# A change to a kernel

A Trainium2 kernel in Tile. Each change is traced through the code before it is run; then its result is given, and at the end why.

## The inputs

From the reference program:

~~~python
D_MODEL = 1024
BATCH = 1
SEQ = 1024
DEPTH = 2
DEC_BATCH = 8
DEC_SEQ = 4
PAST_LEN = 8192
PAGE_SIZE = 128
N_EVEN = (DEPTH + 1) // 2
N_ODD = DEPTH // 2
A_WIDTH = D_MODEL // 2
A_GROUP = 16
A_GROUPS = A_WIDTH // A_GROUP
A_STATE = 64
S5_MIN_STEP = 1e-3
S5_MAX_STEP = 1e-1
B_WIDTH = D_MODEL // 2
B_EXPAND = 128
B_HEADS = B_WIDTH // B_EXPAND
B_KDIM = B_EXPAND
B_VDIM = B_WIDTH // B_HEADS
B_CHUNK = 16
EVEN_SPLITS = tuple(int(s) for s in np.cumsum([A_WIDTH, A_WIDTH, B_WIDTH, B_WIDTH, B_WIDTH]))
EVEN_IN = 2 * A_WIDTH + 4 * B_WIDTH
C_HEAD = 64
C_HEADS = D_MODEL // C_HEAD
C_DECAY_LORA = max(32, int(round(1.8 * D_MODEL ** 0.5 / 32)) * 32)
C_AAA_LORA = max(32, int(round(1.8 * D_MODEL ** 0.5 / 32)) * 32)
C_MV_LORA = max(32, int(round(1.3 * D_MODEL ** 0.5 / 32)) * 32)
C_GATE_LORA = max(32, int(round(0.6 * D_MODEL ** 0.8 / 32)) * 32)
C_VRES_LAYERS = max(N_ODD - 1, 0)
DECAY_SCALE = math.exp(-0.5)
RMS_EPS = 1e-6
GN_EPS = 64e-5
~~~

The reference program's inputs, by name, type and shape:

~~~text
x_prompt: float32 [1, 1024, 1024]
x_sample: float32 [8, 4, 1024]
state_ssm_re: float32 [1, 8, 32, 64]
state_ssm_im: float32 [1, 8, 32, 64]
state_hgrn: float32 [1, 8, 4, 128, 128]
state_wkv: float32 [1, 8, 16, 64, 64]
state_shift: float32 [1, 8, 1024]
norm_w: float32 [2, 1024]
final_norm_w: float32 [1024]
even_w_in: float32 [1, 1024, 3072]
even_w_out: float32 [1, 1024, 1024]
ssm_lambda_re: float32 [1, 32, 64]
ssm_lambda_im: float32 [1, 32, 64]
ssm_log_step: float32 [1, 32]
ssm_b_re: float32 [1, 32, 64, 16]
ssm_b_im: float32 [1, 32, 64, 16]
ssm_c_re: float32 [1, 32, 16, 64]
ssm_c_im: float32 [1, 32, 16, 64]
ssm_d: float32 [1, 32, 16]
ssm_glu_w: float32 [1, 512, 512]
ssm_glu_b: float32 [1, 512]
hgrn_lower_bounds: float32 [1, 512]
hgrn_norm_w: float32 [1, 128]
rw_mix: float32 [1, 6, 1024]
rw_w_rkvz: float32 [1, 4, 1024, 1024]
rw_w0: float32 [1, 1024]
rw_w1: float32 [1, 1024, 64]
rw_w2: float32 [1, 64, 1024]
rw_a0: float32 [1, 1024]
rw_a1: float32 [1, 1024, 64]
rw_a2: float32 [1, 64, 1024]
rw_v0: float32 [0, 1024]
rw_v1: float32 [0, 1024, 32]
rw_v2: float32 [0, 32, 1024]
rw_g1: float32 [1, 1024, 160]
rw_g2: float32 [1, 160, 1024]
rw_k_k: float32 [1, 1024]
rw_k_a: float32 [1, 1024]
rw_r_k: float32 [1, 16, 64]
rw_ln_w: float32 [1, 1024]
rw_ln_b: float32 [1, 1024]
rw_w_o: float32 [1, 1024, 1024]
~~~

## The kernel

This version passes the check below. Parts that the changes do not touch are left out, as marked.

~~~python
import math
from contextlib import ExitStack, contextmanager
import concourse.bass as bass
import concourse.tile as tile
from concourse import mybir
from concourse.masks import make_identity
F32 = mybir.dt.float32
F32R = mybir.dt.float32r
U32 = mybir.dt.uint32
I32 = mybir.dt.int32
AF = mybir.ActivationFunctionType
ALU = mybir.AluOpType
# ... lines 13 to 17 left out
KT = D // 128
CH = 352
NCH = 3
UN = 2
# ... lines 22 to 27 left out
class Builder:
    def __init__(self, tc, I, O, dbg=None):
# ... lines 30 to 33 left out
        self.stagger, self.lead, self.rate, self.rate1 = 4, 4, 1.25, 2.0
# ... lines 35 to 52 left out
    def split(self, hi, lo, x, lo_pool=False):
        self.nc.scalar.activation(hi, x, AF.Copy)
        e = self.nc.gpsimd if lo_pool else self.nc.vector
        e.tensor_tensor(out=lo, in0=x, in1=hi.bitcast(F32), op=ALU.subtract)
    def weights(self, src, nk, m=128, name="w", q=None):
# ... lines 58 to 62 left out
        self.split(wh, wl, ws)
        return wh, wl
    def dense(self, w, xh, xl, out, m=128):
        wh, wl = w
        nk = len(xh)
        for c in range(NCH):
            c0 = c * CH
            ps = self.pp.tile([128, CH], F32, tag="d", name="dps", bufs=2)
            for k in range(nk):
                a, b = xh[k][:, c0:c0 + CH], xl[k][:, c0:c0 + CH]
# ... lines 73 to 75 left out
            with self.tc.high_priority():
# ... lines 77 to 103 left out
    def load_x(self, xp):
# ... lines 105 to 123 left out
        xh, xl = [], []
        for k in range(KT):
# ... lines 126 to 130 left out
            a = self.xx.tile([128, NT], F32R, tag="xh", name="xh", bufs=8)
            b = self.xx.tile([128, NT], F32R, tag="xl", name="xl", bufs=8)
            self.split(a, b, xn)
            xh.append(a)
            xl.append(b)
        return xh, xl
    def proj_in(self, xh, xl, order):
        nc = self.nc
        W = self.I["even_w_in"][0]
        for m in order:
# ... lines 141 to 149 left out
            self.dense(w, xh, xl, out)
# ... lines 151 to 165 left out
    def s5_params(self, keep, sp):
# ... lines 167 to 244 left out
        while k < 8:
# ... lines 246 to 282 left out
        for tr, ti, n in ((jr, ji, 16), (ir, ii, 8)):
# ... lines 284 to 288 left out
            while 2 * k < n:
# ... lines 290 to 308 left out
        for t, (x, y) in ((self.h0, ("re", "im")), (self.h0s, ("im", "re"))):
            for q in range(2):
                st = sp.tile([128, 128], F32, tag="st", name="st", bufs=2)
                for c, nm in ((0, x), (64, y)):
                    self.dma(st[:, c:c + 64], I[f"state_ssm_{nm}"][0, 4 * q:4 * q + 4].rearrange("b g p -> (b g) p"))
                ps = self.pp.tile([128, 128], F32, tag="x", name="hps", bufs=6)
                nc.tensor.transpose(ps, st, self.ident)
# ... lines 316 to 423 left out
    def s5_finish(self, sp):
# ... lines 425 to 427 left out
        ft = sp.tile([128, 128], F32, tag="st", name="st", bufs=2)
# ... lines 429 to 431 left out
        for q in range(2):
            ps = self.pp.tile([128, 128], F32, tag="x", name="fps", bufs=6)
            nc.tensor.transpose(ps, self.sfin[:, 4 * q:4 * q + 4, :].rearrange("p b g -> p (b g)"), self.ident)
            ft = sp.tile([128, 128], F32, tag="st", name="st", bufs=2)
# ... lines 436 to 601 left out
    def split_tiles(self, tiles):
        xh, xl = [], []
        for k, x in enumerate(tiles):
            a = self.xx.tile([128, NT], F32R, tag="xh", name="xh", bufs=8)
            b = self.xx.tile([128, NT], F32R, tag="xl", name="xl", bufs=8)
            self.split(a, b, x, lo_pool=k % 2 == 1)
            xh.append(a)
            xl.append(b)
        return xh, xl
# ... lines 611 to 631 left out
    def proj_out(self, sp, W, src, res, out_d, name):
# ... lines 633 to 638 left out
        xh, xl = self.split_tiles(cat)
        for m in range(KT):
# ... lines 641 to 643 left out
            self.dense(w, xh, xl, lambda ps, c0, n: V.tensor_tensor(
# ... lines 645 to 647 left out
    def l1_pools(self, st):
        P = lambda name, **kw: st.enter_context(self.tc.tile_pool(name=name, bufs=1, **kw))
        self.pp, self.wp, self.xx, self.ev = P("l1ps", space=PSUM), P("l1w"), P("l1x"), P("l1e")
        self.prep, self.ch = P("pre"), P("chn")
    def PS(self, *sh):
        return self.pp.tile([128, *sh], F32, tag="m", name="m", bufs=2)
    def weights2(self, src, nk, m=128, name="w"):
        with self.tc.high_priority():
            wh = self.wp.tile([128, nk, m], F32R, tag="wh", name=f"{name}h", bufs=2)
            wl = self.wp.tile([128, nk, m], F32R, tag="wl", name=f"{name}l", bufs=2)
            for k in range(0, nk, 4):
                ws = self.wp.tile([128, 4, m], F32, tag="ws", name=f"{name}s", bufs=2)
                if isinstance(src, tuple):
                    for i, x in enumerate(src):
# ... lines 662 to 664 left out
                self.split(wh[:, k:k + 4], wl[:, k:k + 4], ws)
        return wh, wl
    def stage(self, tag, *sh, dt=F32):
        return self.prep.tile([128, *sh], dt, tag=tag, name=tag, bufs=2 if tag in ("ek", "es", "ea", "er") else 1)
    def bank(self):
        return self.pp.tile([128, 512], F32, tag="d", name="dps", bufs=4)
    def dense2(self, w, xs, cuts, out, m=128):
        wh, wl = w
        ps = [self.bank() for _ in cuts]
        for k, (a, b) in enumerate(xs):
            for p, (c0, n) in zip(ps, cuts):
                for i, (u, v) in enumerate(((wh, a), (wh, b), (wl, a))):
                    self.nc.tensor.matmul(p[:m, :n], u[:, k, :], v[:, c0:c0 + n], start=k == 0 and i == 0,
                                          stop=k == len(xs) - 1 and i == 2)
        with self.tc.high_priority():
            for p, (c0, n) in zip(ps, cuts):
                out(p[:m, :n], c0, n)
    def norm1(self, hf):
# ... lines 683 to 703 left out
        for p0, q in cuts:
            ps = self.bank()
            nc.tensor.matmul(ps[:, :q], self.ones, acc[:, p0:p0 + q], start=True, stop=True)
            A.activation(rs[:, p0:p0 + q], ps[:, :q], AF.Sqrt, bias=self.eps, scale=1.0 / D)
        V.reciprocal(out=rs[:, :n], in_=rs[:, :n])
        for k, x in enumerate(self.xn):
# ... lines 710 to 717 left out
                G.tensor_copy(x[:, 0:1], self.edge[:, k:k + 1])
                G.tensor_copy(self.last[:, k, 0:1], x[:, 512:513])
                G.tensor_copy(self.last[:, k, 1:9].unsqueeze(2), smp[:, :, NS:NS + 1])
            else:
                G.memset(x[:, 0:1], 0.0)
                G.tensor_copy(self.edge[:, k:k + 1], x[:, 512:513])
            if "xn1" in self.dbg:
                self.nc.sync.dma_start(self.dbg["xn1"][k, :, c0:c0 + 512], x[:, 1:513])
        if hf:
            lo = self.stage("BK", KT, 128)
            for q in range(2):
                ps = self.PS(4, 128)
                for j in range(4):
                    nc.tensor.transpose(ps[:9, j], self.last[:, 4 * q + j], self.ident)
                self.evac(lo[:9, 4 * q:4 * q + 4], ps[:9], 512)
            lf = lo[:].rearrange("p k f -> p (k f)")
            self.dma(self.O["p_shift"][0], lf[0:1])
            self.dma(self.O["s_shift"][0], lf[1:9])
    def l1_constants(self, kp):
        nc, V = self.nc, self.nc.vector
        K = lambda name, *sh: kp.tile([128, *sh], F32, name=name)
        self.edge, self.last, self.sh = K("edge", KT), K("last", KT, 9), K("sh", KT, NB)
        self.omix = K("omix", 6 * KT)
        V.tensor_scalar(out=self.omix, in0=self.mix, scalar1=-1.0, scalar2=1.0, op0=ALU.mult, op1=ALU.add)
        sl = self.stage("BK", KT, 128)
        self.dma(sl[:8].rearrange("p k f -> p (k f)"), self.I["state_shift"][0])
        ps = self.PS(KT, NB)
        for k in range(KT):
            nc.tensor.transpose(ps[:, k], sl[:8, k], self.ident[:8, :8])
        self.evac(self.sh, ps, KT * NB)
        self.rs1 = K("rs1", 544)
        V.memset(self.rs1, 1.0)
        V.memset(self.rs1[:, 0:512].rearrange("p (n c) -> p n c", c=64)[:, :, 0:1], 0.0)
        V.memset(self.rs1[:, 512:544].rearrange("p (b t) -> p b t", t=NS)[:, :, 0:1], 0.0)
        self.SA = [K(f"SA{p}", 64) for p in range(KT)]
    def pair(self, n):
        return [self.xx.tile([128, 544], F32R, tag=t, name=t, bufs=self.nxh) for t in ("xh", "xl")]
    def cut(self, t, n, m=128):
        h, l = self.pair(n)
        self.split(h[:m, :n], l[:m, :n], t[:m, :n])
        return h, l
    def mixed(self, hf, m):
        V, A = self.nc.vector, self.nc.scalar
        c0, n, cuts = HALF[hf]
        xs = []
        with self.tc.high_priority():
            for k, x in enumerate(self.xn):
                j = m * KT + k
                c, o = self.mix[:, j:j + 1], self.omix[:, j:j + 1]
                xh, xl = self.pair(n)
                for p0 in (0, 256):
                    t, y = (self.ev.tile([128, 288], F32, tag=g, name=g, bufs=2) for g in ("mt", "mx"))
                    A.activation(t[:, 0:256], x[:, 1 + p0:257 + p0], AF.Copy, scale=o)
                    V.scalar_tensor_tensor(out=y[:, 0:256], in0=x[:, p0:p0 + 256], scalar=c, in1=t[:, 0:256],
                                           op0=ALU.mult, op1=ALU.add)
                    q = 256
                    if hf and p0:
                        smp = x[:, 513:553].rearrange("p (b t) -> p b t", t=NS + 1)
                        s3 = lambda t: t[:, 256:288].rearrange("p (b t) -> p b t", t=NS)
# ... lines 777 to 783 stand in the diff
        src = self.I["rw_g2"][0, :, 128 * t:128 * t + 128]
        T = lambda tag, dt: self.wp.tile([128, 2, 128], dt, tag=tag, name=tag, bufs=2)
        with self.tc.high_priority():
            ws, wh, wl = T("w2s", F32), T("w2h", F32R), T("w2l", F32R)
            self.dma2(ws[:, 0], src[0:128])
            self.dma2(ws[0:32, 1], src[128:160])
            self.split(wh[:, 0], wl[:, 0], ws[:, 0])
            self.split(wh[0:32, 1], wl[0:32, 1], ws[0:32, 1])
            self.evac(wh[32:64, 1], ws[0:32, 1], 128)
            self.evac(wh[64:96, 1], wl[0:32, 1].bitcast(F32), 128)
        return wh, wl
    def product(self, ps, w, x, c0, n, first, last):
        (wh, wl), (xh, xl) = w, x
        cs = slice(c0, c0 + n)
        self.nc.tensor.matmul(ps, wh, xh[:, cs], start=first, stop=False)
        self.nc.tensor.matmul(ps, wh, xl[:, cs], start=False, stop=False)
        self.nc.tensor.matmul(ps, wl, xh[:, cs], start=False, stop=last)
    def evt(self, name="ev"):
        return self.ev.tile([128, 544], F32, tag="ev", name=name, bufs=3)
    def l1_first(self, hf):
        nc, I, V, A = self.nc, self.I, self.nc.vector, self.nc.scalar
        c0, n, cuts = HALF[hf]
        cs = slice(c0, c0 + n)
        lo = self.evt("lora")
        for nm, m, r0 in (("w", 1, 0), ("a", 4, 64)):
            xs = self.mixed(hf, m)
            w = self.weights2(I[f"rw_{nm}1"][0], KT, m=64)
            self.dense2(w, xs, cuts, (lambda ps, q0, q: A.activation(lo[0:64, q0:q0 + q], ps, AF.Tanh)) if nm == "w" else
                        (lambda ps, q0, q: A.activation(lo[64:128, q0:q0 + q], ps, AF.Copy)), m=64)
            yield
        wa = self.cut(lo, n)
        wh, wl = self.weights2((I["rw_w2"][0], I["rw_a2"][0]), KT)
        for m in range(KT):
            for r0, bias, dst, name in ((0, self.w0, self.sw_d, "sw"), (64, self.a0, self.a_d, "aa")):
                rs, ev = slice(r0, r0 + 64), self.evt()
                for q0, q in cuts:
                    ps = self.bank()[:, :q]
                    self.product(ps, (wh[rs, m], wl[rs, m]), (wa[0][rs], wa[1][rs]), q0, q, True, True)
                    A.activation(ev[:, q0:q0 + q], ps, AF.Sigmoid, bias=bias[:, m:m + 1])
                self.dma2(dst[m][:, cs], ev[:, :n])
                self.dump(name, ev, (m, slice(0, 128), cs))
            yield
        for j, m, dst, name in ((0, 0, self.r_d, "r"), (1, 2, self.k_d, "k"), (2, 3, self.v_d, "v")):
            xs = self.mixed(hf, m)
            for t in range(KT):
                w = self.weights2(I["rw_w_rkvz"][0, j, :, 128 * t:128 * t + 128], KT)
                ev = self.evt()
                self.dense2(w, xs, cuts, lambda ps, q0, q: self.evac(ev[:, q0:q0 + q], ps, q))
                self.dma2(dst[t][:, cs], ev[:, :n])
                if name in self.dbg:
                    self.dma(self.dbg[name][t][:, cs], ev[:, :n])
                if name == "k":
                    self.rwkv_pre(hf, t)
                    if t % 4 == 3:
                        self.rwkv_inverse(hf, t // 4)
                yield
    def l1_gate(self, hf):
        nc, I, V, A = self.nc, self.I, self.nc.vector, self.nc.scalar
        c0, n, cuts = HALF[hf]
        xs = self.mixed(hf, 5)
        gs = []
        for r0, m in ((0, 128), (128, 32)):
            w = self.weights2(I["rw_g1"][0, :, r0:r0 + m], KT, m=m)
            t = self.evt("gl")[:, :n]
# ... lines 848 to 854 stand in the diff
                A.activation(g[0:32], t[0:32], AF.Copy)
                V.tensor_tensor(out=g[32:64], in0=t[0:32], in1=g[0:32].bitcast(F32), op=ALU.subtract)
                A.activation(g[64:96], t[0:32], AF.Copy)
            yield
        for t in range(KT):
            ms = slice(128 * t, 128 * t + 128)
            w = self.weights2(I["rw_w_rkvz"][0, 3, :, ms], KT)
            ev = self.evt()
            self.dense2(w, xs, cuts, lambda ps, q0, q: A.activation(ev[:, q0:q0 + q], ps, AF.Silu))
            wh, wl = self.second(t)
            for q0, q in cuts:
                ps = self.bank()[:, :q]
                self.product(ps, (wh[:, 0], wl[:, 0]), gs[0], q0, q, True, False)
                nc.tensor.matmul(ps, wh[0:96, 1], g[0:96, q0:q0 + q], start=False, stop=True)
                V.tensor_tensor(out=ev[:, q0:q0 + q], in0=ev[:, q0:q0 + q], in1=ps, op=ALU.mult)
            self.dma2(self.g_d[t][:, c0:c0 + n], ev[:, :n])
            yield
    def rwkv_constants(self, kp):
        nc, G, V, I = self.nc, self.nc.gpsimd, self.nc.vector, self.I
        K = lambda name, *sh, dt=F32: kp.tile([128, *sh], dt, name=name)
        vec = {}
        for nm in ("k_k", "k_a", "ln_w", "ln_b"):
            t = K(nm, KT)
            self.dma(t, I[f"rw_{nm}"][0].rearrange("(k p) -> p k", p=128))
            vec[nm] = t
        t = K("r_k", KT)
        self.dma(t, I["rw_r_k"][0].rearrange("(k h) n -> (h n) k", h=2))
        vec["r_k"] = t
        self.omka = K("omka", KT)
        V.tensor_scalar(out=self.omka, in0=vec["k_a"], scalar1=-1.0, scalar2=1.0, op0=ALU.mult, op1=ALU.add)
        self.rwv = vec
        self.blk, self.blkm = K("blk", 128), K("blkm", 128)
        for t, x in ((self.blk, 1.0), (self.blkm, 1.0 / 64)):
            V.memset(t, 0.0)
            V.memset(t[0:64, 0:64], x)
            V.memset(t[64:128, 64:128], x)
        self.cm = K("cm", 2, 64)
        for r in (0, 64):
            for j in range(2):
                G.affine_select(out=self.cm[r:r + 64, j], in_=self.ones[r:r + 64, 0:64], pattern=[[1, 64]],
                                compare_op=ALU.is_ge, fill=0.0, base=j - 1, channel_multiplier=-1)
        self.bm2 = K("bm2", NB)
        self.cms = K("cms", 2, 32)
        for r in (0, 32, 64, 96):
            o = self.bm2[r:r + 32]
            G.affine_select(out=o, in_=self.ones[r:r + 32, :NB], pattern=[[-NS, NB]], compare_op=ALU.is_ge, fill=0.0,
                            base=0, channel_multiplier=1)
            G.affine_select(out=o, in_=o, pattern=[[NS, NB]], compare_op=ALU.is_ge, fill=0.0, base=NS - 1, channel_multiplier=-1)
            for j in range(2):
                o = self.cms[r:r + 32, j]
                G.affine_select(out=o, in_=self.ones[r:r + 32, 0:32], pattern=[[1, 32]],
                                compare_op=ALU.is_ge, fill=0.0, base=j - 1, channel_multiplier=-1)
                V.tensor_tensor(out=o.rearrange("p (b t) -> p b t", t=NS), in0=o.rearrange("p (b t) -> p b t", t=NS),
                                in1=self.bm2[r:r + 32].unsqueeze(2).broadcast_to([32, NB, NS]), op=ALU.mult)
        self.gneps, self.lnb = K("gneps", 1), K("lnb", 1)
        V.memset(self.gneps, GN_EPS)
        V.memset(self.lnb, 16.0 * math.log(2.0))
        self.SM = [K(f"SM{i}", 5, 32) for i in range(KT)]
        self.PC = [K(f"PC{i}", 24) for i in range(KT)]
    def rwkv_pre(self, hf, p):
        nc = self.nc
        V, G, A = nc.vector, nc.gpsimd, nc.scalar
        T = lambda name, *sh, bufs=1: self.prep.tile([128, *sh], F32, tag=name, name=name, bufs=bufs)
        c1 = lambda t: t[:, p:p + 1]
        W = self.rwv
        SM, PC = self.SM[p], self.PC[p]
        c0, n, cuts = HALF[hf]
        gs = slice(c0, c0 + n)
        k, sw, a, r = (T(x, 544, bufs=2)[:, :n] for x in ("ek", "es", "ea", "er"))
        for t, d in ((k, self.k_d), (sw, self.sw_d), (a, self.a_d), (r, self.r_d)):
            self.dma(t, d[p][:, gs])
        ZR, BK = T("ZR", 8, 2, 64), T("BK", 8, 2, 64)
        t1, t2, t3, t4 = (T(f"e{i}", 544)[:, :n] for i in range(4))
        A.activation(t1, k, AF.Copy, scale=c1(W["k_k"]))
        A.activation(t2, t1, AF.Square)
        for q0, q in cuts:
            cs = slice(q0, q0 + q)
            ps = self.PS(q)
            nc.tensor.matmul(ps, self.blk, t2[:, cs], start=True, stop=True)
            V.tensor_scalar(out=t2[:, cs], in0=ps, scalar1=1e-24, scalar2=None, op0=ALU.max)
        A.activation(t2, t2, AF.Ln, scale=4294967296.0)
        A.activation(t2, t2, AF.Exp, scale=-0.5, bias=self.lnb)
        V.tensor_tensor(out=t1, in0=t1, in1=t2, op=ALU.mult)
        pr = lambda t: t[:, 0:512].rearrange("p (n c) -> p n c", c=64)
        V.tensor_tensor_scan(out=t3, data0=self.rs1[:, :n], data1=sw, initial=0.0, op0=ALU.mult, op1=ALU.add)
        V.tensor_tensor(out=t4, in0=t3, in1=sw, op=ALU.subtract)
        P = sw
        A.activation(P, t3, AF.Exp, scale=-CDEC)
        A.activation(t3, t3, AF.Exp, scale=CDEC)
        A.activation(t4, t4, AF.Exp, scale=-CDEC)
        A.activation(PC[:, 8 * hf:8 * hf + 8].unsqueeze(2), pr(P)[:, :, 63:64], AF.Copy)
        if hf:
            A.activation(PC[:, 16:24].unsqueeze(2), P[:, 512:544].rearrange("p (b t) -> p b t", t=NS)[:, :, NS - 1:NS], AF.Copy)
        def both(e, x, y, main, j):
            e.tensor_tensor(out=main, in0=pr(x), in1=pr(y), op=ALU.mult)
            if hf:
                e.tensor_tensor(out=SM[:, j], in0=x[:, 512:544], in1=y[:, 512:544], op=ALU.mult)
        both(V, t1, t4, ZR[:, :, 0], 0)
        V.tensor_tensor(out=t1, in0=t1, in1=a, op=ALU.mult)
        both(V, t1, t3, BK[:, :, 0], 3)
        A.activation(a, a, AF.Identity, scale=c1(W["k_a"]), bias=c1(self.omka))
        V.tensor_tensor(out=k, in0=k, in1=a, op=ALU.mult)
        both(V, k, t3, BK[:, :, 1], 4)
        both(V, r, P, ZR[:, :, 1], 1)
        V.scalar_tensor_tensor(out=r, in0=r, scalar=c1(W["r_k"]), in1=k, op0=ALU.mult, op1=ALU.mult)
        self.dma(self.rk_d[p][:, gs], r)
        self.dma(self.zr_d[p][:, 8 * hf:8 * hf + 8], ZR)
        self.dma(self.bk_d[p][:, 8 * hf:8 * hf + 8], BK)
        ps = self.PS(8, 64)
        for c in range(8):
            for h in range(2):
                hr = slice(64 * h, 64 * h + 64)
                nc.tensor.matmul(ps[hr, c], BK[hr, c, 0], ZR[hr, c, 0], start=True, stop=True)
        Nt = pr(t4)
        V.tensor_tensor(out=Nt, in0=ps, in1=self.cm[:, 0].unsqueeze(1).broadcast_to([128, 8, 64]), op=ALU.mult)
        self.dma(self.n_d[hf][p], Nt)
    def rwkv_inverse(self, hf, b):
        V, G, A = self.nc.vector, self.nc.gpsimd, self.nc.scalar
        T = lambda name, *sh: self.prep.tile([128, *sh], F32, tag=name, name=name, bufs=1)
        N, X, tm = T("sN", 32, 32), T("sX", 32, 32), T("sT", 272)
        for p in range(4):
            for i in range(2):
                for h in range(2):
                    q = 32 * p + 16 * i + 8 * h
                    src = self.n_d[hf][4 * b + p][64 * h + 32 * i:64 * h + 32 * i + 32, :, 32 * i:32 * i + 32]
                    self.dma(N[q:q + 8], src.rearrange("s c t -> c s t"))
        G.memset(X, 0.0)
        G.memset(X[:].rearrange("p s t -> p (s t)")[:, 0:1024:33], 1.0)
        E = V if (hf, b) in self.sub_dve else G
        for j in range(31):
            n = 31 - j
            w = tm[:, 0:(j + 1) * n].rearrange("p (s t) -> p s t", t=n)
            E.tensor_tensor(out=w, in0=X[:, 0:j + 1, j:j + 1].broadcast_to([128, j + 1, n]),
                            in1=N[:, j, j + 1:32].unsqueeze(1).broadcast_to([128, j + 1, n]), op=ALU.mult)
            E.tensor_tensor(out=X[:, 0:j + 1, j + 1:32], in0=X[:, 0:j + 1, j + 1:32], in1=w, op=ALU.subtract)
        G.dma_start(self.x_d[hf][b], X)
# ... lines 991 to 1023 stand in the diff
    def rwkv_load(self, hf, p, u, st):
        T = lambda name, *sh, bufs: self.ch.tile([128, *sh], F32, tag=name, name=name, bufs=bufs)
        c0, n, cuts = HALF[hf]
        cs = slice(8 * hf + UN * u, 8 * hf + UN * u + UN)
        ZR, BK, DT = T("ZR", UN, 2, 64, bufs=self.nzr), T("BK", UN, 2, 64, bufs=self.nbk), self.DT[self.unit % len(self.DT)]
        self.unit += 1
        self.dma(BK, self.bk_d[p][:, cs])
        self.dma(ZR, self.zr_d[p][:, cs])
        if u == 0:
            if hf:
                self.dma(self.SM[p][:, 2], self.v_d[p][:, SEQ:NT])
            st["y"] = T("y", 544, bufs=3)
        v = T("v", 64 * UN, bufs=self.nbk)
        self.dma(v, self.v_d[p][:, c0 + 64 * UN * u:c0 + 64 * UN * u + 64 * UN])
        x, xn = self.x_d[hf][p // 4], self.xn_d[hf][p // 4]
        q = lambda i, h: slice(32 * (p % 4) + 16 * i + 8 * h + UN * u, 32 * (p % 4) + 16 * i + 8 * h + UN * u + UN)
        DA = T("DA", 2, UN, 32, bufs=self.nbk)
        for h in range(2):
            self.dma(DA[:32, h], xn[q(0, h)].rearrange("q t s -> t q s"))
        for i in range(2):
            for h in range(2):
                o = 64 * h + 32 * i
                self.dma(DT[o:o + 32, :, 32 * i:32 * i + 32], x[q(i, h)].rearrange("c s t -> s c t"))
        st[u] = [ZR, BK, DT, DA, v]
    def rwkv_prep(self, hf, p, u, st):
        nc, pp = self.nc, self.pp
        V, G, A = nc.vector, nc.gpsimd, nc.scalar
        T = lambda name, *sh, bufs=1: self.ch.tile([128, *sh], F32, tag=name, name=name, bufs=bufs)
        PS = self.PS
        f2 = lambda t: t.rearrange("p a s -> p (a s)")
        ZR, BK, DT, DA, v = st[u]
        M, BT, L = T("M", UN, 2, 2, 64, bufs=4), T("BT", UN, 128, bufs=4), T("L", UN, 128, bufs=4)
        st[u] += [M, BT, L]
        G.memset(L[0:64], 0.0)
        pm = [PS(UN, 128) for h in range(2)]
        for c in range(UN):
            for h in range(2):
                hr = slice(64 * h, 64 * h + 64)
                nc.tensor.matmul(pm[h][:, c], f2(BK[hr, c]), f2(ZR[hr, c]), start=True, stop=True)
        for h in range(2):
            V.tensor_tensor(out=f3(M[:, :, h]), in0=pm[h], in1=f2(self.cm[:]).unsqueeze(1).broadcast_to([128, UN, 128]), op=ALU.mult)
        yield
        pt = PS(UN, 128)
        for c in range(UN):
            nc.tensor.transpose(pt[:, c], f2(BK[:, c]), self.ident)
        self.evac(BT, pt, 128 * UN)
        yield
        pt = PS(UN // 2, 128)
        for j in range(UN // 2):
            nc.tensor.transpose(pt[:, j], v[:, 128 * j:128 * j + 128], self.ident)
        for j in range(2):
            self.evac(L[64:128, j:UN:2], pt[64 * j:64 * j + 64], 64 * UN)
        yield
        Y1 = T("Y1", UN, 32, bufs=2)
        ps = PS(UN, 32)
        for h in range(2):
            o = 64 * h + 32
            for c in range(UN):
                nc.tensor.matmul(ps[o:o + 32, c], M[0:32, c, h, 0, 32:64], DA[0:32, h, c], start=True, stop=True)
        for h in range(2):
            self.evac(Y1[64 * h + 32:64 * h + 64], ps[64 * h + 32:64 * h + 64], 32 * UN)
        yield
        ps = PS(UN, 32)
        for h in range(2):
            o = 64 * h
            for c in range(UN):
# ... lines 1090 to 1093 left out
        yield
    def rwkv_chain(self, hf, p, st):
# ... lines 1096 to 1099 left out
        PC, y = self.PC[p], st["y"]
# ... lines 1101 to 1103 left out
        for u in range(8 // UN):
            ZR, BK, DT, DA, v, M, BT, L = st[u]
            Ss = []
            for c in range(UN):
                cc = 8 * hf + UN * u + c
# ... lines 1109 to 1125 left out
                Sn = T("St", 64, bufs=UN + 3) if hf or cc < 7 else self.SA[p]
# ... lines 1127 to 1131 left out
                if c < UN - 1:
                    yield
            py = self.PS(UN, 64)
            for c in range(UN):
# ... lines 1136 to 1141 left out
            self.evac(y[:, 64 * UN * u:64 * UN * u + 64 * UN], py[:].rearrange("p c t -> p (c t)"), 64 * UN)
            st["S"] = S
            st[u] = None
            yield
    def rwkv_tail(self, hf, p, st):
        nc, I, O = self.nc, self.I, self.O
        V, G, A = nc.vector, nc.gpsimd, nc.scalar
        c0, n, cuts = HALF[hf]
        c1 = lambda t: t[:, p:p + 1]
        W, y = self.rwv, st["y"][:, :n]
        if hf:
            pt = self.PS(128)
            nc.tensor.transpose(pt[:64], st["S"], self.ident)
            fs = self.ch.tile([128, 128], F32, tag="fs", name="fs", bufs=1)
            self.evac(fs[:64], pt[:64], 128)
            self.dma2(O["p_wkv"][0, 0, 2 * p:2 * p + 2].rearrange("h v k -> v h k"), fs[:64].rearrange("p (h k) -> p h k", h=2))
            yield
            yield from self.rwkv_sample(p, self.SM[p], self.PC[p], y)
        if "y_rw" in self.dbg:
            self.dma(self.dbg["y_rw"][p][:, c0:c0 + n], y)
        T = lambda name, dt=F32: self.prep.tile([128, 544], dt, tag=name, name=name, bufs=1 if name[1].isdigit() else 2)[:, :n]
        bon, v, g = T("ek"), T("es"), T("ea")
        for t, d in ((bon, self.rk_d), (v, self.v_d), (g, self.g_d)):
            self.dma2(t, d[p][:, c0:c0 + n])
        def within(x, ones, each):
            h, l = T("e0", F32R), T("e1", F32R)
            self.split(h, l, x, lo_pool=True)
            for q0, q in cuts:
                cs = slice(q0, q0 + q)
                ps = self.PS(q)
                nc.tensor.matmul(ps, ones, h[:, cs], start=True, stop=False)
                nc.tensor.matmul(ps, ones, l[:, cs], start=False, stop=True)
                each(cs, ps)
        within(bon, self.blkr, lambda cs, ps: V.tensor_tensor(out=v[:, cs], in0=v[:, cs], in1=ps, op=ALU.mult))
        within(y, self.blkmr, lambda cs, ps: V.tensor_tensor(out=y[:, cs], in0=y[:, cs], in1=ps, op=ALU.subtract))
        rst = T("e2")
        A.activation(rst, y, AF.Square)
        within(rst, self.blkmr, lambda cs, ps: A.activation(rst[:, cs], ps, AF.Ln, bias=self.gneps))
        A.activation(rst, rst, AF.Exp, scale=-0.5)
        V.scalar_tensor_tensor(out=y, in0=y, scalar=c1(W["ln_w"]), in1=rst, op0=ALU.mult, op1=ALU.mult)
        V.scalar_tensor_tensor(out=y, in0=y, scalar=c1(W["ln_b"]), in1=v, op0=ALU.add, op1=ALU.add)
        G.tensor_tensor(out=y, in0=y, in1=g, op=ALU.mult)
        self.dma2(self.o_d[p][:, c0:c0 + n], y)
        yield
    def rwkv_sample(self, p, SM, PC, y):
# ... lines 1187 to 1191 left out
        st = I["state_wkv"][0, :, 2 * p:2 * p + 2]
        SS = self.stage("ZR", 2, NB, 64)
        S0, Sk = SS[:, 0], self.prep.tile([128, NB, 128], F32, tag="sN", name="S0k", bufs=1)
        self.dma2(S0, st.rearrange("b h v k -> (h v) b k"))
        for h in range(2):
            self.dma2(Sk[:64, :, hrs[h]], st[:, h].rearrange("b v k -> v b k"))
# ... lines 1198 to 1202 left out
        PX = self.prep.tile([128, 2, NB, 64], F32, tag="sX", name="PB", bufs=1)
# ... lines 1204 to 1212 left out
        yield
# ... lines 1214 to 1220 left out
        yield
# ... lines 1222 to 1226 left out
        yield
# ... lines 1228 to 1236 left out
        yield
# ... lines 1238 to 1243 left out
        yield
        u = x
        for i in range(NS - 1):
# ... lines 1247 to 1252 left out
            yield
        for h in range(2):
            G.tensor_scalar(out=L[64 * h:64 * h + 32, hrs[h]], in0=u[64 * h:64 * h + 32], scalar1=-1.0, scalar2=None, op0=ALU.mult)
        yield
# ... lines 1257 to 1264 left out
        yield
    def l1_out(self, hf):
# ... lines 1267 to 1274 left out
        yield
        acc = self.stage("er", 544)
        hs = []
        for m in range(KT):
# ... lines 1279 to 1291 left out
            yield
        for i in range(5 if hf else 4):
            q = 128 if i < 4 else 32
            p0 = 128 * i
            ss = self.ev.tile([128, 1], F32, tag="ss", name="ss", bufs=2)
            ps = self.PS(1)
            nc.tensor.matmul(ps[:q], acc[:, p0:p0 + q], self.ones[:, 0:1], start=True, stop=True)
            V.tensor_copy(ss[:q], ps[:q])
            self.rstd_rows(ss[:q], q)
            for f in range(2):
                o = T("ev", 544, bufs=3)[:, 0:512]
                ps = self.bank()
                for j in range(4):
                    nc.tensor.transpose(ps[:q, 128 * j:128 * j + 128], hs[4 * f + j][:, p0:p0 + q], self.ident)
                if f:
                    A.activation(o[:q], ps[:q], AF.Copy, scale=ss[:q])
                else:
                    V.tensor_scalar(out=o[:q], in0=ps[:q], scalar1=ss[:q], scalar2=None, op0=ALU.mult)
                dst = (self.O["y_prompt"][0, c0 + p0:c0 + p0 + 128] if i < 4 else
                       self.O["y_sample"].rearrange("b t d -> (b t) d"))
                self.dma(dst[:, 512 * f:512 * f + 512], o[:q])
            yield
    def build(self):
        tc, nc, I = self.tc, self.nc, self.I
        dt = lambda name, shape: tc.dram_tile(shape, F32, name=name)
        self.xT_d = [dt(f"xT{k}", [128, NT]) for k in range(KT)]
        self.pr_d = {m: dt(f"pr{m}", [128, NT]) for m in range(4, 24)}
        self.u_d = [dt(f"u{m}", [128, 8, 144]) for m in range(4)]
        self.y_d = [dt(f"y{m}", [128, 8, 136]) for m in range(4)]
        self.cat_d = [dt(f"cat{m}", [128, NT]) for m in range(KT)]
        self.h1_d = [dt(f"h1{m}", [128, NT]) for m in range(KT)]
        self.o_d = [dt(f"o{m}", [128, NT]) for m in range(KT)]
        self.pc_d = [dt(f"pc{m}", [2, NB, 64]) for m in range(KT)]
        self.x_d = [[dt(f"xd{h}{m}", [128, 32, 32]) for m in range(2)] for h in range(2)]
        self.xn_d = [[dt(f"xnd{h}{m}", [128, 32, 32]) for m in range(2)] for h in range(2)]
        for nm in ("r", "k", "v", "sw", "a", "g"):
            setattr(self, f"{nm}_d", [dt(f"{nm}d{m}", [128, NT]) for m in range(KT)])
        self.n_d = [[dt(f"nd{h}{m}", [128, 8, 64]) for m in range(KT)] for h in range(2)]
        self.zr_d = [dt(f"zrd{m}", [128, 16, 2, 64]) for m in range(KT)]
        self.bk_d = [dt(f"bkd{m}", [128, 16, 2, 64]) for m in range(KT)]
        self.rk_d = [dt(f"rkd{m}", [128, NT]) for m in range(KT)]
        with tc.tile_pool(name="cst", bufs=1) as self.cp:
            self.constants()
            self.nw0, self.nw1 = self.vec(I["norm_w"][0], "nw0"), self.vec(I["norm_w"][1], "nw1")
            self.mix = self.vec(I["rw_mix"][0].rearrange("m f -> (m f)"), "mix")
            self.w0, self.a0 = self.vec(I["rw_w0"][0], "w0"), self.vec(I["rw_a0"][0], "a0")
            self.fw = self.vec(I["final_norm_w"], "fw")
            self.glub = self.vec(I["ssm_glu_b"][0], "glub")
            with tc.tile_pool(name="sm", bufs=1) as self.sm, self.dense_pools("a"):
                self.layer0()
            with tc.tile_pool(name="rwk", bufs=1) as rk, ExitStack() as st:
                self.l1_pools(st)
                self.rwkv_constants(rk)
                self.l1_constants(rk)
                self.layer1()
    def layer1(self):
        tc, nc = self.tc, self.nc
        self.unit = 0
        self.DT = [self.ch.tile([128, UN, 64], F32, name=f"DT{i}") for i in range(self.nzr + 1)]
        for t in self.DT:
            nc.gpsimd.memset(t, 0.0)
        self.blkr, self.blkmr = (self.ch.tile([128, 128], F32R, name=x) for x in ("blkr", "blkmr"))
        nc.vector.tensor_copy(self.blkr, self.blk)
        nc.vector.tensor_copy(self.blkmr, self.blkm)
        def run(*gs):
            left = [(0.0, 1.0 / r, g) for g, r in gs]
            while left:
                t, d, g = min(left, key=lambda x: x[0])
                left.remove((t, d, g))
                if next(g, self) is not self:
                    left.append((t + d, d, g))
# ... lines 1363 to 1372 stand in the diff
        with ExitStack() as st:
            P = lambda name, **kw: st.enter_context(self.tc.tile_pool(name=name + n, bufs=1, **kw))
            self.pp, self.wp, self.ev, self.xx = P("ps", space=PSUM), P("wp"), P("ev"), P("xx")
            yield
    def layer0(self):
        tc, I = self.tc, self.I
        with tc.tile_pool(name="x0", bufs=1) as xp:
            xh, xl = self.load_x(xp)
        self.proj_in(xh, xl, range(4))
        with tc.tile_pool(name="s5k", bufs=1) as kp:
            with tc.tile_pool(name="s5t", bufs=1) as tp:
                self.s5_params(kp, tp)
            with tc.tile_pool(name="s5", bufs=1) as sp:
                for m in range(4):
                    self.s5_quarter(sp, m)
                self.s5_finish(sp)
        self.proj_in(xh, xl, [b + h for h in range(4) for b in (8, 12, 16, 20)] + list(range(4, 8)))
        with tc.tile_pool(name="hgk", bufs=1) as kp, tc.tile_pool(name="hg", bufs=1) as sp:
            self.hgrn_constants(kp)
            for h in range(4):
                self.hgrn_head(sp, h)
        with tc.tile_pool(name="glu", bufs=1) as sp:
            self.glu(sp)
        with tc.tile_pool(name="po", bufs=1) as sp:
            self.proj_out(sp, I["even_w_out"][0], self.cat_d, self.xT_d, self.h1_d, "h1")
_INS = ["x_prompt", "x_sample", "state_ssm_re", "state_ssm_im", "state_hgrn", "state_wkv", "state_shift", "norm_w",
        "final_norm_w", "even_w_in", "even_w_out", "ssm_lambda_re", "ssm_lambda_im", "ssm_log_step", "ssm_b_re",
        "ssm_b_im", "ssm_c_re", "ssm_c_im", "ssm_d", "ssm_glu_w", "ssm_glu_b", "hgrn_norm_w", "rw_mix", "rw_w_rkvz",
        "rw_w0", "rw_w1", "rw_w2", "rw_a0", "rw_a1", "rw_a2", "rw_g1", "rw_g2", "rw_k_k", "rw_k_a", "rw_r_k",
        "rw_ln_w", "rw_ln_b", "rw_w_o"]
_OUTS = {"y_prompt": (1, 1024, 1024), "y_sample": (8, 4, 1024), "p_re": (1, 1, 32, 64), "p_im": (1, 1, 32, 64),
         "p_hgrn": (1, 1, 4, 128, 128), "p_wkv": (1, 1, 16, 64, 64), "p_shift": (1, 1, 1024), "s_re": (1, 8, 32, 64),
         "s_im": (1, 8, 32, 64), "s_hgrn": (1, 8, 4, 128, 128), "s_wkv": (1, 8, 16, 64, 64), "s_shift": (1, 8, 1024)}
def kernel(**inputs):
    import numpy as np
    from concourse import bacc
    from concourse.bass_utils import run_bass_kernel_spmd
    nc = bacc.Bacc("TRN2", target_bir_lowering=False, num_devices=1)
    arrays, I, O = {}, {}, {}
    for name in _INS:
        a = np.ascontiguousarray(inputs[name])
        arrays[f"in_{name}"] = a
        I[name] = nc.dram_tensor(f"in_{name}", a.shape, mybir.dt.from_np(a.dtype), kind="ExternalInput").ap()
    for name, shape in _OUTS.items():
        O[name] = nc.dram_tensor(f"out_{name}", shape, F32, kind="ExternalOutput").ap()
    with tile.TileContext(nc) as tc:
        Builder(tc, I, O).build()
    r = run_bass_kernel_spmd(nc, [arrays], core_ids=[0])
    return tuple(r.results[0][f"out_{name}"] for name in _OUTS)
~~~

## The check

Each version is built for the chip and then run in the instruction-level simulator with its race detector on. The run must end, and the outputs must be finite and agree with the reference within bounds. A version can fail by a data race, a semaphore race, a deadlock, NaN or inf, wrong values, a read of memory that it has not written, or a refusal by the build. The simulator fills memory that was never written with NaN and refuses most reads of bytes that still belong to an earlier tile. Tile gives a tile its slot at its first write; tiles of one tag take their slots in the order in which the code first writes them, while other ready work may be reordered; a deadlock over slots is found when the kernel is built.

## Change 1, to the kernel above

~~~diff
--- before.py
+++ after.py
@@ -777,7 +777,7 @@
                         A.activation(s3(t), smp[:, :, 1:5], AF.Copy, scale=o)
                         V.scalar_tensor_tensor(out=s3(y), in0=smp[:, :, 0:4], scalar=c, in1=s3(t), op0=ALU.mult, op1=ALU.add)
                         q = 288
-                    self.split(xh[:, p0:p0 + q], xl[:, p0:p0 + q], y[:, :q])
+                    self.split(xh[:, p0:p0 + q], xl[:, p0:p0 + q], y[:, :q], lo_pool=True)
                 xs.append((xh, xl))
         return xs
     def second(self, t):
@@ -848,7 +848,8 @@
             self.dense2(w, xs, cuts, lambda ps, q0, q: A.activation(t[:m, q0:q0 + q], ps, AF.Sigmoid), m=m)
             if m == 128:
                 h, l = (self.ev.tile([128, 544], F32R, tag=x, name=x, bufs=1)[:, :n] for x in ("gh", "gl"))
-                self.split(h, l, t)
+                with self.tc.high_priority():
+                    self.split(h, l, t)
                 gs.append((h, l))
             else:
                 g = self.ev.tile([128, 544], F32R, tag="gs", name="gs", bufs=1)[:, :n]
@@ -991,33 +992,37 @@
         Xn = T("sN", 32, 32)
         A.activation(Xn, X[:].rearrange("q s t -> q t s"), AF.Copy)
         G.dma_start(self.xn_d[hf][b], Xn)
-    def chains(self, hf):
+    def chains(self):
         so, lead = self.stagger, self.lead
-        st = [dict() for _ in range(KT)]
-        prep = [[self.rwkv_prep(hf, p, u, st[p]) for u in range(8 // UN)] for p in range(KT)]
-        chain = [self.rwkv_chain(hf, p, st[p]) for p in range(KT)]
-        tail = [self.rwkv_tail(hf, p, st[p]) for p in range(KT)]
+        todo = [(hf, p) for hf in range(2) for p in range(KT)]
+        st = [dict() for _ in todo]
+        prep = [[self.rwkv_prep(hf, p, u, st[i]) for u in range(8 // UN)] for i, (hf, p) in enumerate(todo)]
+        chain = [self.rwkv_chain(hf, p, st[i]) for i, (hf, p) in enumerate(todo)]
+        tail = [self.rwkv_tail(hf, p, st[i]) for i, (hf, p) in enumerate(todo)]
         def advance(g, n=1000):
             for _ in range(n):
                 if next(g, self) is self:
                     return
-        for slot in range(-lead, so * (KT - 1) + 12):
-            for p in range(KT):
-                c = slot - so * p
+        N = len(todo)
+        for slot in range(-lead, so * (N - 1) + 12):
+            for i, (hf, p) in enumerate(todo):
+                c = slot - so * i
                 if 0 <= c + lead < 8 and (c + lead) % UN == 0:
-                    self.rwkv_load(hf, p, (c + lead) // UN, st[p])
-            for p in range(KT):
-                c = slot - so * p
+                    self.rwkv_load(hf, p, (c + lead) // UN, st[i])
+            for i in range(N):
+                c = slot - so * i
                 if 0 <= c < 8:
-                    advance(prep[p][c // UN])
-                    advance(chain[p], 1)
-            for p in range(KT):
-                if slot - so * p >= 8:
-                    advance(tail[p], 4)
-            for p in range(KT):
-                c = slot - so * p
+                    advance(prep[i][c // UN])
+                    advance(chain[i], 1)
+            for i in range(N):
+                if slot - so * i >= 8:
+                    advance(tail[i], 4)
+            for i in range(N):
+                c = slot - so * i
                 if -UN <= c < 8 - UN:
-                    advance(prep[p][(c + UN) // UN], 6 // UN)
+                    advance(prep[i][(c + UN) // UN], 6 // UN)
+            if slot >= so * (KT - 1) + 12:
+                self.half_done = True
             yield
         for g in tail:
             advance(g)
@@ -1363,10 +1368,15 @@
         self.norm1(0)
         run((self.l1_first(0), 1))
         run((self.l1_gate(0), 1))
+        self.half_done = False
         self.norm1(1)
-        run((self.l1_first(1), 1), (self.chains(0), self.rate))
-        run((self.l1_gate(1), 1), (self.chains(1), self.rate1))
-        run((self.l1_out(0), 1))
+        def second_half():
+            yield from self.l1_first(1)
+            yield from self.l1_gate(1)
+            while not self.half_done:
+                yield
+            yield from self.l1_out(0)
+        run((second_half(), 1), (self.chains(), self.rate))
         run((self.l1_out(1), 1))
     @contextmanager
     def dense_pools(self, n):
~~~

### Trace

1. The diff, hunk by hunk.
   - `mixed`: the split passes `lo_pool=True`. It touches tags "xh", "xl" and "mx".
   - `l1_gate`: the split into "gh" and "gl" goes under `high_priority()`.
   - `chains`: one generator over 16 (hf, p) items replaces two of 8. It touches DRAM tiles zr_d, bk_d, v_d, x_d, xn_d, rk_d and g_d, tiles SA, SM and PC, tags of `ch`, and a new flag `half_done`.
   - `layer1`: `second_half` strings `l1_first(1)`, `l1_gate(1)` and `l1_out(0)` together and runs beside `chains()` at `self.rate`.

2. `mixed`. With `lo_pool`, `e = self.nc.gpsimd` and the subtract reads `y[:, :q]` and `hi.bitcast(F32)`, writing `lo`. Is any operand in PSUM, which the Trainium skill's PSUM page closes to GpSimd? `y` comes from `self.ev` and `xh`, `xl` from `self.xx`, whose SBUF tiles `split_tiles` also hands to the Pool form. For hf=0, q=256 twice; for hf=1 the second piece has q=288, so columns 0..543 are covered. `hi` is written by ScalarE just before under the same name, and Tile makes that dependency. The hunk is legal.

3. `l1_gate`. The split reads `t`, written by the Sigmoid evacuations of `dense2`. Priority alters which ready instruction goes first, while the read-after-write edge on `t` is still recorded. No new tile or slot is added, so this closes.

4. Trip counts of `chains()`. N=16, so=4, lead=4: `range(-4, 4*15+12)` is slots -4 to 71. Item 0 loads u=0 at slot -4 and chains at slots 0 to 7. Item 8, which is (hf=1, p=0), loads u=0 when c+lead=0, so c=-4 and slot=32-4=28. Item 15 begins loading at slot 56, chains through slot 67, and its tail starts at 68; the closing `for g in tail` drains the remainder. Indices stay within 16.

5. Does the carried state hold across halves? Chain 0 of hf=0 writes `self.SA[p]` at cc=7, in slot 7. Item 8 starts its chain at slot 32. The lines reading SA are left out, but every hf=1 chain comes 32 slots after its hf=0 twin. PC columns are `8 * hf` apart, so pre of hf=1 does not overwrite columns 0 to 7. That closes for the printed lines.

6. Does `l1_out(0)` see all of o_d's first half? `half_done` becomes True at slot 40. Item 7 (hf=0, p=7) has its tail at slot 36; with hf=0 the tail has a single yield at its end, so one `advance(tail[i], 4)` finishes it. The writes to o_d precede the flag. The wait loop also yields each turn, so chains can progress. This closes.

7. Do hf=1 items see what `l1_first(1)` writes? Formerly `chains(1)` was created only after `run` of `l1_first(1)` had finished; that ordering is now gone and only `run`'s clock remains. The clock picks `min(left, key=lambda x: x[0])`, with d=1 for `second_half` and d=1/1.25=0.8 for chains. Step j of `second_half` runs at time j; slot s runs at time 0.8*(s+4).

8. Yields of `l1_first(1)`:
   - w and a: j=0, 1.
   - the eight m turns: j=2 to 9.
   - r: j=10 to 17.
   - k: j=18 to 25, with `rwkv_pre(1, t)` in each and `rwkv_inverse` at t=3 and t=7, so j=21 and 25.
   - v: j=26 to 33.

   First trip: slot -4 at time 0 loads hf=0 data, all written by the earlier `run((self.l1_first(0), 1))`. Middle trip: slot 28 at time 0.8*32=25.6.

9. What does slot 28 read? `rwkv_load(1, 0, 0, st[8])` reads `self.bk_d[0]` and `self.zr_d[0]`, columns 8 and 9, written at j=18. It reads x_d[1][0] and xn_d[1][0], written at j=21. It also has `self.dma(self.SM[p][:, 2], self.v_d[p][:, SEQ:NT])` and `self.dma(v, self.v_d[p][:, c0 + 64 * UN * u:...])`. The definition of HALF is left out; with SEQ=1024 and 512-column halves, c0 for hf=1 is 512, so the second read takes columns 512 to 639.

10. Who writes those bytes first? Only `self.dma2(dst[t][:, cs], ev[:, :n])` with dst=`self.v_d` and t=0, at j=26, time 26. At 25.6 the clock has let j=25 (time 25) run, and `second_half` stands at 26. The minimum is 25.6, so chains goes first. The two loads are therefore traced before the store. The hf=0 pass of `l1_first` wrote only columns 0 to 511 of `v_d[0]`, so columns 512 to 639 and 1024 to 1055 have never been written.

11. Could Tile put the store before the load? It derives dependencies from the traced order: here read, then write. The edge is write-after-read, and the store waits for the load. The load has no producer to wait for, so it takes unwritten DRAM bytes on every schedule. Accumulated rounding of 0.8 is far below the 0.4 margin. Left-out lines 35 to 52 could change `rate`; the printed value is 1.25.

12. Are other loads early? u=1 of item 8 is slot 30, time 27.2, after j=26. Item 9 is slot 32, time 28.8, after its v at j=27. Item 10 is slot 36, time 32, after j=28. Later items gain 2.2 per trip. For xn_d[1][1], item 12 loads at slot 44, time 38.4, after j=25. Only the first trip of item 8 is short.

13. Is g_d in time? `l1_gate(1)` has two lora yields at j=34 and 35, then t=0 at j=36. Item 8's tail begins at slot 40, time 35.2, but yields once before `rwkv_sample` and about ten times within it; at four per slot the `g_d` load comes in slot 42, time 36.8, after 36. Item 9's tail starts at slot 44, time 38.4, after j=37. This closes narrowly.

14. `l1_out(0)` now shares tags such as "er" and "ev" with running tails; the tags of `hs` are in left-out lines, so no slot cycle can be shown or excluded.

15. Weighing. The read of `v_d[0]` ahead of its only writer is certain from the trace order. It feeds SM[0] and v of (1, 0), hence L and the state. The forecast is a read of never-written memory, met when slot 28's loads run; should the simulator only pass the fill through, it would appear as NaN further on. A slot deadlock from step 14 ranks below, as only possible.

Verdict before the run: it reads memory that it has not written, or goes out of bounds (chance of passing: 6 in 100).

### Result

The version produced NaN or inf.

~~~text
NonfiniteError: vd0_149 has 4096 nan elements, 100%
~~~

## Why change 1 failed

Another version passed the same check. Against the failing version:

~~~diff
--- before.py
+++ after.py
@@ -836,6 +836,8 @@
                     self.rwkv_pre(hf, t)
                     if t % 4 == 3:
                         self.rwkv_inverse(hf, t // 4)
+                if name == "v" and hf:
+                    self.made["v"] += 1
                 yield
     def l1_gate(self, hf):
         nc, I, V, A = self.nc, self.I, self.nc.vector, self.nc.scalar
@@ -869,6 +871,8 @@
                 nc.tensor.matmul(ps, wh[0:96, 1], g[0:96, q0:q0 + q], start=False, stop=True)
                 V.tensor_tensor(out=ev[:, q0:q0 + q], in0=ev[:, q0:q0 + q], in1=ps, op=ALU.mult)
             self.dma2(self.g_d[t][:, c0:c0 + n], ev[:, :n])
+            if hf:
+                self.made["g"] += 1
             yield
     def rwkv_constants(self, kp):
         nc, G, V, I = self.nc, self.nc.gpsimd, self.nc.vector, self.I
@@ -1005,6 +1009,9 @@
                     return
         N = len(todo)
         for slot in range(-lead, so * (N - 1) + 12):
+            while any(hf and (c == -lead and self.made["v"] <= p or c == 8 and self.made["g"] <= p)
+                      for (hf, p), c in ((x, slot - so * i) for i, x in enumerate(todo))):
+                yield
             for i, (hf, p) in enumerate(todo):
                 c = slot - so * i
                 if 0 <= c + lead < 8 and (c + lead) % UN == 0:
@@ -1021,7 +1028,7 @@
                 c = slot - so * i
                 if -UN <= c < 8 - UN:
                     advance(prep[i][(c + UN) // UN], 6 // UN)
-            if slot >= so * (KT - 1) + 12:
+            if slot > so * (KT - 1) + 8:
                 self.half_done = True
             yield
         for g in tail:
@@ -1368,7 +1375,7 @@
         self.norm1(0)
         run((self.l1_first(0), 1))
         run((self.l1_gate(0), 1))
-        self.half_done = False
+        self.half_done, self.made = False, {"v": 0, "g": 0}
         self.norm1(1)
         def second_half():
             yield from self.l1_first(1)
~~~

`vd0_149` is likely `self.v_d[0]`, and 4096 elements is 128 × 32. That is the source of `self.dma(self.SM[p][:, 2], self.v_d[p][:, SEQ:NT])`, since `DEC_BATCH` × `DEC_SEQ` is 32; the `v` load would have 128 × 128 = 16384.

Chains slot 28 runs at 0.8 × 32 = 25.6, while the v step for t=0 of `l1_first(1)` runs at 26. The load is therefore traced before `self.dma2(dst[t][:, cs], ev[:, :n])` writes those columns. Tile sees a read and then a write, so the load has no producer and takes the NaN fill. The rule comes from the code's trace order; the message confirms it. In the original kernel, `chains(1)` ran only after `l1_first(1)` had finished, which protected the same load.

The repair counts each stored v tile with `self.made["v"] += 1`, starts the counter at 0, and makes a slot yield while `c == -lead and self.made["v"] <= p`. The store is then traced first and the load gets its dependency: a cure, not a silenced check.

A chip (not run) would be harmed too: the load would take whatever bytes the DRAM tile held, because nothing orders it after its only writer.

The trace in hindsight. Steps 8 to 11 decided it: v for t=0 at j=26, the load at 25.6, so write-after-read only. None of these four proves false. Step 10 named both early loads; 4096 = 128 × 32 points to the `SEQ:NT` one, the earlier of the two in `rwkv_load`. Step 15 put a refused read first and NaN second; the run reported NaN, on the source itself. Step 11's doubt over left-out lines changing `rate`, and step 9's unseen `HALF`, are settled as far as this load goes. Step 14 says that `l1_out(0)` shares "er" and "ev" with running tails, which the print does not bear out: no printed line of `rwkv_tail` or `rwkv_sample` uses either tag, and part of `rwkv_sample` is left out. The passing version still runs `l1_out(0)` beside the chains, so no slot deadlock arose there.

To carry over. When two generators that ran one after the other are interleaved by a rate, compute the time of each DRAM tile's first load against the step that stores it, since Tile orders only what was traced first.
